# A change to a kernel

A Trainium2 kernel in raw Bass. Each change is traced through the code before it is run; then its result is given, and at the end why.

## The inputs

From the reference program:

~~~python
D_MODEL = 1024
BATCH = 1
SEQ = 256
DEPTH = 1
N_META = 16
BLOCK = 128
WINDOW = 128
ATTN_PAD = BLOCK - N_META
ATTN_WIDTH = D_MODEL // 2
HEAD_DIM = 64
N_Q_HEADS = ATTN_WIDTH // HEAD_DIM
N_KV_HEADS = 2
GQA = N_Q_HEADS // N_KV_HEADS
KV_WIDTH = N_KV_HEADS * HEAD_DIM
SSM_WIDTH = D_MODEL - ATTN_WIDTH
SSM_CH = 16
SSM_GROUPS = SSM_WIDTH // SSM_CH
SSM_STATE = 64
DT_MIN = 0.001
DT_MAX = 0.1
IN_WIDTH = ATTN_WIDTH + 2 * KV_WIDTH + SSM_WIDTH
PEER_HEADS = 8
PEER_N_KEYS = 128
PEER_EXPERTS = PEER_N_KEYS * PEER_N_KEYS
PEER_TOPK = 16
PEER_DK = 256
PEER_HALF = PEER_DK // 2
PEER_CHUNK = 256
NORM_EPS = 1e-6
MASK_VALUE = -1e30
DEPTH_2 = 2
A_HEADS = D_MODEL // (2 * HEAD_DIM)
B_HEADS = D_MODEL // (4 * HEAD_DIM)
C_HEADS = D_MODEL // (2 * HEAD_DIM)
D_HEADS = D_MODEL // (2 * HEAD_DIM)
D_KV_HEADS = D_HEADS // 4
A_W = A_HEADS * HEAD_DIM
B_W = B_HEADS * 2 * HEAD_DIM
C_W = C_HEADS * HEAD_DIM
D_W = D_HEADS * HEAD_DIM
D_KV_W = D_KV_HEADS * HEAD_DIM
MOBA_TOPK = 3
def setup_inputs(seed=0):
    out = dict(first_inputs(seed))
    for name, value in second_inputs(seed + 1).items():
        if name != "x":
            out[name + "_2"] = value
    return out
def setup_inputs(seed=0):
    import zlib
    import numpy as np
    out = dict(_drawn_inputs(seed))
    spreads = {}
    factors = {'q_norm_g': 3.518,
     'k_norm_g': 3.047,
     'attn_sinks': 38.056,
     'ssm_a_re': 8.0,
     'ssm_glu_b': 5.324,
     'attn_out_g': 3.241,
     'ssm_out_g': 3.164,
     'norm2_g': 3.062,
     'qkn_e_2': 6.618,
     'lam_e_2': 3.998,
     'subln_e_2': 4.211,
     'ln_o_2': 3.708,
     'qkn_o_2': 8.0,
     'phi_pe_2': 7.138}
    for name, (base, spread) in spreads.items():
        noise = np.random.default_rng([zlib.crc32(name.encode()), seed]).standard_normal(out[name].shape)
        drawn = base * np.exp(spread * noise) if base else spread * noise
        out[name] = jnp.asarray(drawn.astype(out[name].dtype))
    for name, factor in factors.items():
        out[name] = (out[name] * factor).astype(out[name].dtype)
    return out
~~~

## The kernel

This version passes the check below. Parts that the changes do not touch are left out, as marked.

~~~python
from contextlib import ExitStack
import numpy as np
import concourse.bass as bass
from concourse import mybir
ALU = mybir.AluOpType
ACT = mybir.ActivationFunctionType
AX = mybir.AxisListType
F32 = mybir.dt.float32
U32 = mybir.dt.uint32
P = 128
D = 1024
KT = D // P
SEQ = 256
QT = SEQ // P
META = 16
TOK = META + SEQ
DH = 64
W_HEADS = 8
EPS = 1e-6
MASKED = 1e30
# ... lines 21 to 24 left out
SC = 16
SN = 64
ST = SG * SN // P
PH = 8
NKEY = 128
TOPK = 16
# ... lines 31 to 58 left out
class Weights:
    def __init__(self, nc, ctx, dram):
        self.ring = ctx.enter_context(nc.sbuf_tensor("w_ring", [P, RING, KT, CHUNK], F32))
        self.loaded = [ctx.enter_context(nc.semaphore(f"w_loaded{i}")) for i in range(RING)]
        self.used = ctx.enter_context(nc.semaphore("w_used"))
        self.dram = dram
# ... lines 65 to 77 left out
    def at(self, i, k, a, b):
        return self.ring[:, i % RING, k, a:b]
class Signal:
    def __init__(self, sem):
        self.sem, self.base, self.added = sem, 0, 0
    def add(self, n=1):
        self.added += n
        return self.sem, n
    def at(self, n):
        return self.sem, self.base + n
    def close(self):
        self.base, self.added = self.base + self.added, 0
class Chain:
    def __init__(self, eng, sem):
        self.eng, self.sem, self.n = eng, sem, 0
    def step(self, ins):
        self.mark(ins)
        self.wait()
    def mark(self, ins):
        self.n += 1
        ins.then_inc(*self.sem.add())
    def wait(self):
        self.eng.wait_ge(*self.sem.at(self.n))
def bc(ap, n):
    return ap.unsqueeze(2).to_broadcast([ap.shape[0], ap.shape[1], n])
def bm(ap, n):
    return ap.unsqueeze(1).to_broadcast([ap.shape[0], n, ap.shape[1]])
# ... lines 105 to 108 left out
class Stage:
    def __init__(self, nc, name, core):
        self.nc, self.name, self.core = nc, name, core
        self.ctx = ExitStack()
        self.open = []
    def sb(self, name, shape, dt=F32):
        return self.ctx.enter_context(self.nc.sbuf_tensor(f"{self.name}_{name}", shape, dt))
    def sem(self, name):
        if name not in self.core.signals:
            self.core.signals[name] = Signal(self.core.enter_context(self.nc.semaphore(name)))
        self.open.append(self.core.signals[name])
        return self.open[-1]
# ... lines 121 to 127 left out
def norm_transpose(nc, core, name, t, src, gain, groups, weights, freed, meta=None, first=None):
# ... lines 129 to 134 left out
    with Stage(nc, name, core) as s:
# ... lines 136 to 140 left out
        summed, mean, root, normed, turned, placed, vchain, achain = (
            s.sem(x) for x in ("summed", "mean", "root", "normed", "turned", "placed", "vchain", "achain"))
        with nc.Block(no_gpsimd_drain=True) as block:
# ... lines 144 to 161 left out
            def _(dve):
# ... lines 163 to 175 left out
                for n, (a, rows, _, i) in enumerate(parts):
                    if groups:
# ... lines 178 to 183 left out
                        for g in range(G):
                            ins = dve.tensor_scalar(xn[0:rows, i, g * w:(g + 1) * w], a[:, g * w:(g + 1) * w],
                                                    rstd[0:rows, i * G + g:i * G + g + 1], None, ALU.mult)
                            ins.then_inc(*normed.add())
# ... lines 188 to 191 left out
            def _(pe):
                for n, (a, rows, _, i) in enumerate(parts):
                    if groups:
                        pe.wait_ge(*normed.at(G * (n + 1)))
                    for h in range(2):
# ... lines 197 to 199 left out
                        for k in range(4):
                            x = xn[0:rows, i, :] if groups else a
                            c = (4 * h + k) * P
                            ins = pe.transpose(t.PS[u % 4][:, k * P:k * P + rows], x[:, c:c + P],
                                               t.ident[0:rows, 0:rows])
                        ins.then_inc(*turned.add())
class HeadNorms:
    def __init__(self, s, groups):
# ... lines 208 to 213 left out
        self.squared, self.mean, self.root = s.sem("h_squared"), s.sem("h_mean"), s.sem("h_root")
        self.steps = s.sem("h_steps")
# ... lines 216 to 231 left out
        ch = self.chain
# ... lines 233 to 244 left out
def project(nc, core, name, t, jobs, weights, freed, loads=(), ahead=None, norms=(), spans=None):
    with Stage(nc, name, core) as s:
        summed, out_v, out_a, landed = (s.sem(x) for x in ("summed", "out_v", "out_a", "landed"))
# ... lines 248 to 256 left out
        with nc.Block(no_gpsimd_drain=True) as block:
            @block.sync
            def _(sp):
                for dst, src in loads:
                    sp.dma_start(dst, src).then_inc(*landed.add(16))
                weights.load_until(sp, freed)
                if loads:
                    sp.wait_ge(*landed.at(16 * len(loads)))
            @block.tensor
            def _(pe):
                for i, (pairs, rows, width, _, _, chunk, last) in enumerate(jobs):
# ... lines 268 to 272 left out
                    for k, (a, b) in enumerate(pairs):
                        ins = pe.matmul(t.PS[i % 6][0:rows, 0:width], a, b, start=k == 0, stop=k == n - 1)
                    ins.then_inc(*summed.add())
# ... lines 276 to 293 left out
            def _(act):
                if ahead_a is not None:
                    ahead_a(act)
                for i, (_, rows, width, dst, kind, _, _) in enumerate(jobs):
                    if not on_v[i]:
                        act.wait_ge(*summed.at(i + 1))
                        act.activation(dst, t.PS[i % 6][0:rows, 0:width], ACT.Copy).then_inc(*out_a.add())
# ... lines 301 to 311 left out
def head_norm(nc, core, name, t, parts, weights, freed, ready=()):
    with Stage(nc, name, core) as s:
        total = sum(a.shape[1] for a, _ in parts)
# ... lines 315 to 320 left out
        squared, mean, root, normed, turned, placed, vchain = (
            s.sem(x) for x in ("squared", "mean", "root", "normed", "turned", "placed", "vchain"))
# ... lines 323 to 328 left out
        with nc.Block(no_gpsimd_drain=True) as block:
# ... lines 330 to 347 left out
            def _(dve):
# ... lines 349 to 359 left out
                def scale(n):
# ... lines 361 to 389 left out
            def _(pe):
                nd = 0
                for i, (n, heads, _, _, _) in enumerate(turns):
# ... lines 393 to 401 left out
                    pe.transpose(t.PS[i % 6][:, 0:rows], x, t.ident[0:rows, 0:rows]).then_inc(*turned.add())
def attention(nc, core, name, t, units, outs, weights, freed, bias, sinks=None, twice=None):
    NU = len(units)
    R = 3
    with Stage(nc, name, core) as s:
# ... lines 407 to 411 left out
        den = s.sb("den", [P, NU])
        dsk = s.sb("dsk", [P, NU])
        rden = s.sb("rden", [P, NU])
        pt = s.sb("pt", [P, 2, 3, P])
        scored, least, expd, sunk, counted, turned, placed, mixed, written, vch = (
            s.sem(x) for x in ("scored", "least", "expd", "sunk", "counted", "turned", "placed", "mixed",
# ... lines 418 to 425 left out
        with nc.Block(no_gpsimd_drain=True) as block:
# ... lines 427 to 430 left out
            def _(pe):
                def scores(i):
# ... lines 433 to 436 left out
                    for n, (k, _) in enumerate(keys):
                        w = k.shape[1]
                        ins = pe.matmul(t.PS[i % 2][:, c:c + w], q, k, start=True, stop=True)
                        c += w
                    ins.then_inc(*scored.add())
                def turn(i):
                    pe.wait_ge(*(counted if twice is not None else expd).at(i + 1))
# ... lines 444 to 446 left out
                    for n, (k, _) in enumerate(units[i][1]):
                        w = k.shape[1]
                        ins = pe.transpose(t.PS[2 + i % 2][0:w, n * P:(n + 1) * P], pc[:, i % R, c:c + w],
                                           t.ident[:, :])
                        c += w
                    ins.then_inc(*turned.add())
                def mix(i):
                    _, keys, _, o, (c0, c1) = units[i]
                    pe.wait_ge(*placed.at(i + 1))
                    for n, (k, v) in enumerate(keys):
                        w = k.shape[1]
                        ins = pe.matmul(t.PS[4 + o][:, c0:c1], pt[0:w, i % 2, n, :], v, start=n == 0,
                                        stop=n == len(keys) - 1)
                    ins.then_inc(*mixed.add())
# ... lines 461 to 468 left out
            def _(dve):
                ch = Chain(dve, vch)
                def low(i):
# ... lines 472 to 474 left out
                    if i >= R:
                        dve.wait_ge(*expd.at(i - R + 1))
# ... lines 477 to 479 left out
                def count(i):
                    w = sum(k.shape[1] for k, _ in units[i][1])
                    dve.wait_ge(*expd.at(i + 1))
                    if i >= R:
                        dve.wait_ge(*turned.at(i - R + 1))
                    dve.tensor_tensor_reduce(pc[:, i % R, 0:w], pr[:, i % R, 0:w], twice(i), 1.0, 0.0,
                                             ALU.mult, ALU.add, den[:, i:i + 1]).then_inc(*counted.add())
# ... lines 487 to 503 left out
                def out(o):
                    dst, rows = outs[o]
                    a, b = first_u[o], last[o] + 1
                    dve.wait_ge(*expd.at(b))
# ... lines 508 to 518 left out
                    dve.tensor_tensor(dst, ps, bc(rden[:, a:b], w), ALU.mult).then_inc(*written.add())
# ... lines 520 to 530 left out
            def _(act):
                for i in range(NU):
# ... lines 533 to 537 left out
                    act.activation(pr[:, i % R, 0:w], sb_[:, i % R, 0:w], ACT.Exp, bias=mn[:, i:i + 1],
                                   scale=-1.0, **kw).then_inc(*expd.add())
                    if sinks is not None:
                        act.activation(dsk[:, i:i + 1], sinks(i), ACT.Exp, bias=mn[:, i:i + 1],
                                       scale=-1.0).then_inc(*sunk.add())
class SsmTables:
# ... lines 544 to 549 left out
    def work(self, s):
# ... lines 551 to 553 left out
        dt_, th, mag, nr, ni, den, u1, u2, frac, kk = (self.dt, self.th, self.mag, self.nr, self.ni, self.den,
                                                       self.u1, self.u2, self.frac, self.kk)
        dts, turns_out, sines, tch = (s.sem(x) for x in ("dts", "turns_out", "sines", "tch"))
# ... lines 557 to 586 left out
        def scalar(act):
# ... lines 588 to 591 left out
            act.activation(SIN[:, :, :], wv[:, :, :], ACT.Sin, scale=6.283185).then_inc(*sines.add())
            act.activation(COS[:, :, :], COS[:, :, :], ACT.Sin, bias=t.col("halfpi"),
                           scale=-6.283185).then_inc(*sines.add())
        return vector, scalar
def ssm(nc, core, t, tb, weights, freed):
    with Stage(nc, "ssm", core) as s:
# ... lines 598 to 601 left out
        diagd = s.sb("diagd", [P, 4, P])
# ... lines 603 to 611 left out
        loaded, coefs, vch, driven, rotated, added, scanned, turned_v, turned_p, summed = (
            s.sem(x) for x in ("loaded", "coefs", "vch", "driven", "rotated", "added",
                               "scanned", "turned_v", "turned_p", "summed"))
        geld, zturned, zplaced, gated, biased, sigd = (
            s.sem(x) for x in ("geld", "zturned", "zplaced", "gated", "biased", "sigd"))
        with nc.Block(no_gpsimd_drain=True) as block:
            @block.sync
            def _(sp):
                for a, b in ((br, "b_re"), (bi, "b_im"), (cr, "c_re"), (ci, "c_im")):
                    sp.dma_start(a[:, :, :], t.dram[b]).then_inc(*loaded.add(16))
# ... lines 622 to 625 left out
            def _(act):
                for q in range(QT):
                    act.wait_ge(*summed.at(ST + 1))
                    act.activation(z[:, q, :], t.PS[4 + q][:, :], ACT.Gelu).then_inc(*geld.add())
# ... lines 630 to 633 left out
            def _(dve):
# ... lines 635 to 680 left out
                for q in range(QT):
                    dve.wait_ge(*zturned.at(q + 1))
                    dve.tensor_copy(zT[:, :, q * P:(q + 1) * P],
                                    t.PS[q][:, :].rearrange("p (k m) -> p k m", k=4)).then_inc(*zplaced.add())
                for q in range(QT):
                    dve.wait_ge(*gated.at(q + 1))
                    dve.tensor_tensor(gl[:, q, :], t.PS[2 + q][:, :], t.row("glu_b"), ALU.add).then_inc(*biased.add())
# ... lines 688 to 712 left out
            def _(pe):
                pe.wait_ge(*loaded.at(16 * 5))
                pe.wait_ge(*coefs.at(1))
                for q in range(QT):
                    for a in range(4):
                        ins = pe.matmul(t.PS[4 + q][:, a * P:(a + 1) * P],
                                        t.uT[:, a, META + q * P:META + (q + 1) * P], diagd[:, a, :],
                                        start=a == 0, stop=a == 3, skip_group_check=True)
                ins.then_inc(*summed.add())
                def drive(j):
# ... lines 723 to 725 left out
                    pe.matmul(t.PS[2 * b][:, 0:TOK], br[:, j, :], t.uT[:, j // 4, :], start=True, stop=True)
                    pe.matmul(t.PS[2 * b + 1][:, 0:TOK], bi[:, j, :], t.uT[:, j // 4, :], start=True,
                              stop=True).then_inc(*driven.add())
                def out(j):
# ... lines 730 to 734 left out
                    for q in range(QT):
                        for x, c in ((0, cpr), (1, cnr), (2, cni), (3, cni)):
                            ins = pe.matmul(t.PS[4 + q][:, 2 * SC * j:2 * SC * (j + 1)],
                                            g4[:, b, x, q * P:(q + 1) * P], c[:, j, :], start=False,
                                            stop=x == 3, skip_group_check=True)
                    ins.then_inc(*summed.add())
# ... lines 741 to 745 left out
                for q in range(QT):
                    pe.wait_ge(*geld.at(q + 1))
                    for k in range(4):
                        ins = pe.transpose(t.PS[q][:, k * P:(k + 1) * P], z[:, q, k * P:(k + 1) * P], t.ident[:, :])
                    ins.then_inc(*zturned.add())
                for q in range(QT):
                    pe.wait_ge(*zplaced.at(q + 1))
                    for k in range(4):
                        ins = pe.matmul(t.PS[2 + q][:, :], zT[:, k, q * P:(q + 1) * P], glu_w[:, k, :],
                                        start=k == 0, stop=k == 3)
# ... lines 756 to 762 stand in the diff
        qT = s.sb("qT", [P, 2, 2, SEQ])
        queried, qcopied, scored_k, scopied, keys_in, landed = (
            s.sem(x) for x in ("queried", "qcopied", "scored_k", "scopied", "keys_in", "landed"))
        ahead_v, ahead_a = ahead(s)
        v = s.sb("v", [P, 2, TOPK])
        iu = s.sb("iu", [P, 2, TOPK], U32)
        fi = s.sb("fi", [P, 2, TOPK])
        rest = s.sb("rest", [P, TOPK * TOPK])
        cand = s.sb("cand", [P, TOPK, TOPK])
        sc = s.sb("sc", [P, 2, TOPK])
        cu = s.sb("cu", [P, TOPK], U32)
        cab = s.sb("cab", [P, 2, TOPK], U32)
        cf = s.sb("cf", [P, 2, TOPK])
        eq = s.sb("eq", [P, 2, TOPK, TOPK])
        e = s.sb("e", [P, 2, TOPK])
        ef = s.sb("ef", [P, TOPK])
        idx = s.sb("idx", [P, NI, TOPK], U32)
        nm = s.sb("nm", [P, NI])
        ex = s.sb("ex", [P, NI, TOPK])
        den = s.sb("den", [P, NI])
# ... lines 783 to 802 stand in the diff
                sp.wait_ge(*landed.at(16 * len(loads)))
            @block.vector
            def _(dve):
                ch = Chain(dve, vch)
                def top16(vals, inds, x, n):
                    r = rest[:, 0:n]
                    ch.step(dve.max(vals[:, 0:8], x))
                    ch.mark(dve.max_index(inds[:, 0:8], vals[:, 0:8], x))
                    ch.step(dve.match_replace(r, vals[:, 0:8], x, -3.0e38))
                    ch.step(dve.max(vals[:, 8:16], r))
                    ch.step(dve.max_index(inds[:, 8:16], vals[:, 8:16], r))
                def best_keys(it, side):
                    q, h = divmod(it, PH)
                    dve.wait_ge(*scopied.at(QT * (h + 1)))
                    top16(v[:, side, :], iu[:, side, :], S[:, q, 2 * h + side, :], NKEY)
                def best_pairs(it):
                    ch.mark(dve.tensor_copy(fi[:, :, :], iu[:, :, :]))
                    ch.step(dve.tensor_tensor(cand[:, :, :], bc(v[:, 0, :], TOPK), bm(v[:, 1, :], TOPK), ALU.add))
                    if it >= 2:
                        dve.wait_ge(*expd.at(it - 1))
                    scs = sc[:, it % 2, :]
                    top16(scs, cu[:, :], cand[:, :, :].rearrange("p a b -> p (a b)"), TOPK * TOPK)
                def expert_numbers(it):
                    scs = sc[:, it % 2, :]
                    ch.mark(dve.tensor_scalar(nm[:, it:it + 1], scs[:, 0:1], -1.0, None, ALU.mult))
                    ch.mark(dve.tensor_scalar(cab[:, 0, :], cu[:, :], 4, None, ALU.logical_shift_right))
                    ch.step(dve.tensor_scalar(cab[:, 1, :], cu[:, :], 15, None, ALU.bitwise_and))
                    ch.step(dve.tensor_copy(cf[:, :, :], cab[:, :, :]))
                    for side in range(2):
                        ch.step(dve.tensor_tensor(eq[:, side], bc(cf[:, side, :], TOPK), bm(t.row("iota16"), TOPK),
                                                  ALU.is_equal))
                        ch.step(dve.tensor_tensor(eq[:, side], eq[:, side], bm(fi[:, side, :], TOPK), ALU.mult))
                    ch.step(dve.tensor_reduce(e[:, :, :], eq[:, :, :, :], AX.X, ALU.add))
# ... lines 836 to 842 stand in the diff
                        part(it)
                def dot(it):
                    q = it // PH
                    for k in range(TOPK):
                        n = it * TOPK + k
                        dve.wait_ge(*ul[n % RU].at(16 * (n // RU + 1)))
                        dve.tensor_tensor_reduce(ur[:, n % RU, :], ur[:, n % RU, :], t.HN[:, q, :], 1.0, 0.0, ALU.mult,
# ... lines 850 to 872 stand in the diff
                def weigh(it):
                    act.wait_ge(*chosen.at(it + 1))
                    act.activation(ex[:, it, :], sc[:, it % 2, :], ACT.Exp, bias=nm[:, it:it + 1],
                                   accum_out=den[:, it:it + 1]).then_inc(*expd.add())
                def copy_scores(h):
                    for side in range(2):
                        act.wait_ge(*queried.at(2 * h + side + 1))
                        if h >= 2:
                            act.wait_ge(*scored_k.at(QT * (h - 1)))
                        act.activation(qT[:, h % 2, side, :], t.PS[4 + side][:, 0:SEQ],
                                       ACT.Copy).then_inc(*qcopied.add())
                    for q in range(QT):
                        act.wait_ge(*scored_k.at(QT * h + q + 1))
                        act.activation(S[:, q, 2 * h:2 * h + 2, :],
                                       t.PS[6 + q][:, 0:2 * NKEY].rearrange("p (a b) -> p a b", a=2),
                                       ACT.Copy).then_inc(*scopied.add())
                ahead_a(act)
                copy_scores(0)
                copy_scores(1)
                weigh(0)
                copy_scores(2)
                for it in range(NI):
                    if it + 3 < PH:
                        copy_scores(it + 3)
                    if it + 1 < NI:
# ... lines 898 to 910 stand in the diff
                    n = it * TOPK + k
                    if k == 0:
                        pool.wait_ge(*chosen.at(it + 1))
                    if n >= RU:
                        pool.wait_ge(*dotted.at(n - RU + 1))
                    pool.indirect_dma_start(ur[:, n % RU, :], None, t.dram["peer_u"],
                                            bass.IndirectOffsetOnAxis(ap=idx[:, it, k:k + 1], axis=0)
# ... lines 918 to 927 stand in the diff
                for it in range(NI):
                    for k in range(TOPK):
                        if it + 1 < NI:
                            rows_u(it + 1, k)
                        rows_v(it, k)
            @block.tensor
            def _(pe):
                def scores(h):
                    i = FIRST["w_query"] + h // PER
                    weights.wait(pe, i)
                    if h:
                        pe.wait_ge(*qcopied.at(2 * h))
                    for side in range(2):
                        c = (2 * (h % PER) + side) * P
                        for k in range(KT):
                            ins = pe.matmul(t.PS[4 + side][:, 0:SEQ], weights.at(i, k, c, c + P), t.XT[:, k, META:],
                                            start=k == 0, stop=k == KT - 1)
                        ins.then_inc(*queried.add())
                    if h % PER == PER - 1:
                        pe.wait_ge(*queried.at(2 * h + 2))
                        pe.sem_inc(weights.used, 1)
                    pe.wait_ge(*qcopied.at(2 * h + 2))
                    if h:
                        pe.wait_ge(*scopied.at(QT * h))
                    for q in range(QT):
                        for side in range(2):
                            ins = pe.matmul(t.PS[6 + q][:, side * NKEY:(side + 1) * NKEY],
# ... lines 955 to 976 stand in the diff
        ob = s.sb("ob", [P, QT * 4, 2 * DH])
        sq = s.sb("sq", [P, QT * 4, 2 * DH])
        ss, rt, rs = (s.sb(x, [P, QT * 4]) for x in ("ss", "rt", "rs"))
        ld = s.sb("ld", [P, 2, DH])
        le = s.sb("le", [P, 4])
        sgz, lams, lexp, vch, squared, mean, root = (
            s.sem(x) for x in ("sgz", "lams", "lexp", "vch", "squared", "mean", "root"))
        with nc.Block(no_gpsimd_drain=True) as block:
            @block.sync
            def _(sp):
                weights.load_until(sp, freed)
# ... lines 988 to 998 left out
            def _(dve):
                ch = Chain(dve, vch)
# ... lines 1001 to 1013 left out
                ch.step(dve.reciprocal(rs[:, :], rt[:, :]))
                ch.step(dve.tensor_scalar(rs[:, :], rs[:, :], 1.0 - LAM_INIT, None, ALU.mult))
                ch.step(dve.tensor_tensor(ob[:, :, :], ob[:, :, :], bc(rs[:, :], 2 * DH), ALU.mult))
                ch.step(dve.tensor_tensor(ob[:, :, :], ob[:, :, :], bm(t.row("subln"), QT * 4), ALU.mult))
# ... lines 1018 to 1022 left out
def odd_gates(nc, core, t, pj, branches, weights, freed):
    with Stage(nc, "ogate", core) as s:
# ... lines 1025 to 1027 left out
        opened, vch = s.sem("opened"), s.sem("vch")
        with nc.Block(no_gpsimd_drain=True) as block:
            @block.sync
            def _(sp):
                weights.load_until(sp, freed)
# ... lines 1033 to 1053 left out
def compress(nc, core, t, pj, ck, weights, freed):
    NC = 15
    with Stage(nc, "cmp", core) as s:
# ... lines 1057 to 1063 left out
        loaded, doubled, turned, placed, hidden, pcopied, active, done, vch = (
            s.sem(x) for x in ("loaded", "doubled", "turned", "placed", "hidden", "pcopied", "active", "done",
                               "vch"))
        with nc.Block(no_gpsimd_drain=True) as block:
            @block.sync
            def _(sp):
                sp.dma_start(w1[:, :, :, :], t.dram["phi_w1"]).then_inc(*loaded.add(16))
                sp.dma_start(w2[:, :, :], t.dram["phi_w2"]).then_inc(*loaded.add(16))
                sp.dma_start(pe_t[:, :, :], t.dram["phi_pe"]).then_inc(*loaded.add(16))
                weights.load_until(sp, freed)
            @block.vector
            def _(dve):
# ... lines 1076 to 1091 left out
                dve.tensor_copy(pcol[:, :], t.PS[4][:, 0:2]).then_inc(*pcopied.add())
# ... lines 1093 to 1095 left out
            def _(pe):
                pe.wait_ge(*doubled.at(1))
                for i in range(QT * 4):
# ... lines 1099 to 1101 left out
                    pe.transpose(t.PS[i % 4][:, 0:P], dbl[:, q, a].rearrange("p x d -> p (x d)"),
                                 t.ident[:, :]).then_inc(*turned.add())
                pe.wait_ge(*loaded.at(48))
                for x in range(2):
                    for j in range(16):
                        ins = pe.matmul(t.PS[4][:, x:x + 1], w1[:, x, j, :], pe_t[:, x, j:j + 1],
                                        start=j == 0, stop=j == 15)
                ins.then_inc(*hidden.add())
                pe.wait_ge(*placed.at(2 * QT * 4))
                for x in range(2):
                    for j in range(16):
                        rhs = KC[:, 2 * x:2 * x + 2, 2 * j:2 * j + 16 * (NC - 1) + 1:16]
                        ins = pe.matmul(t.PS[5][:, x * 2 * NC:(x + 1) * 2 * NC].rearrange("p (h n) -> p h n", h=2),
                                        w1[:, x, j, :], rhs, start=j == 0, stop=j == 15)
                ins.then_inc(*hidden.add())
                pe.wait_ge(*active.at(2))
                for x in range(2):
                    for h in range(2):
                        ins = pe.matmul(t.PS[6][0:NC, (2 * x + h) * DH:(2 * x + h + 1) * DH],
                                        hid[:, x, h * NC:(h + 1) * NC], w2[:, x, :], start=True, stop=True)
                ins.then_inc(*done.add())
# ... lines 1123 to 1136 left out
def build(nc, dram, out):
    t = Tensors()
    t.dram = dram
    with Core() as core:
        def sb(name, shape, dt=F32):
            return core.enter_context(nc.sbuf_tensor(name, shape, dt))
        t.PS = [core.enter_context(nc.psum_tensor(f"bank{i}", [P, 512], F32)) for i in range(8)]
        t.ident = sb("ident", [P, P])
# ... lines 1145 to 1149 left out
        t.bias = sb("alibi", [P, 8, 2 * P])
        t.window = sb("window", [P, 2 * P + META])
# ... lines 1152 to 1157 left out
        def save(src):
            saved = core.enter_context(nc.semaphore("saved"))
            with nc.Block(no_gpsimd_drain=True) as block:
                @block.sync
                def _(sp):
                    sp.dma_start(out.rearrange("(q p) d -> p q d", p=P), src).then_inc(saved, 16)
                    sp.wait_ge(saved, 16)
        with Stage(nc, "load", core) as s1:
            xm = s1.sb("xm", [META, D])
            with nc.Block(no_gpsimd_drain=True) as block:
                @block.sync
                def _(sp):
                    sp.dma_start(xm[:, :], dram["meta_tokens"]).then_inc(toks[2], 16)
                    for q in range(QT):
                        sp.dma_start(t.X[:, q, :], dram["x"][q * P:(q + 1) * P, :]).then_inc(toks[q], 16)
                    w.load_until(sp, 0)
                @block.scalar
                def _(act):
                    for a, n in ((t.ident[:, :], "ident"), (t.cols[:, :], "cols")):
                        act.dma_start(a, dram[n]).then_inc(base, 16)
                    for a, n in ((t.rows[:, :], "rows"), (t.window[:, :], "window")):
                        act.dma_start(a, dram[n]).then_inc(late, 16)
# ... lines 1180 to 1205 left out
                    QTt = s2.sb("QT", [P, 4, SEQ])
# ... lines 1207 to 1236 left out
        with Stage(nc, "px", core) as s1:
            t.HN = s1.sb("HN", [P, QT, D])
            S = s1.sb("S", [P, QT, 2 * PH, NKEY])
            norm_transpose(nc, core, "n3", t, t.X, "norm2", 1, w, 5)
            hss, hrt = s1.sb("hss", [P, QT]), s1.sb("hrt", [P, QT])
            def tokens_normed(st):
                hn_sum, hn_root, hn_steps = (st.sem(x) for x in ("hn_sums", "hn_roots", "hn_steps"))
# ... lines 1244 to 1280 left out
        alibi = lambda i, s=lambda h: h: t.bias[:, s(i % 8), P:] if i < 8 else t.bias[:, s(i % 8), :]
        f = FIRST["w_in_e"]
        norm_transpose(nc, core, "n4", t, t.X, "ln_e", 1, w, f)
        with Stage(nc, "ev", core) as s1:
# ... lines 1285 to 1296 left out
            with Stage(nc, "ev2", core) as s2:
# ... lines 1298 to 1301 left out
                attention(nc, core, "a3", t,
# ... lines 1303 to 1305 left out
                          w, f + 8, lambda i: alibi(i, lambda h: 2 * (h // 2) + 1))
# ... lines 1307 to 1311 left out
        with Stage(nc, "od", core) as s1:
# ... lines 1313 to 1317 left out
            with Stage(nc, "od1", core) as s2:
# ... lines 1319 to 1321 left out
                attention(nc, core, "a4", t,
                          causal(T[0], T[1], pj, lambda h: 1024 + h * DH, 512, lambda q, h: q, hcols),
                          [(t.mixed[:, q, 0:512].rearrange("p (h d) -> p h d", d=DH), None) for q in range(QT)],
                          w, f + 8, alibi)
            with Stage(nc, "od2", core) as s2:
# ... lines 1327 to 1344 left out
                attention(nc, core, "a5", t, both, outs, w, f + 8, lambda i: alibi(i % 16))
# ... lines 1346 to 1354 left out
        save(t.X[:, :, :])
def constants():
    f = np.float32
    p = np.arange(P)[:, None]
    c = np.arange(2 * P)[None, :]
    dist = p + P - c
    slopes = 2.0 ** -np.arange(1, 9)
    alibi = np.where(dist[:, None, :] >= 0, slopes[None, :, None] * dist[:, None, :], MASKED)
    window = np.concatenate([np.where((dist >= 0) & (dist < 128), 0.0, MASKED), np.zeros((P, META))], 1)
    count = (dist >= 0) * ((dist <= 128).astype(int) + (dist % 4 == 0) + (dist % 16 == 0))
# ... lines 1365 to 1371 stand in the diff
    cols = np.zeros((P, NCOLS), f)
    rows = np.zeros(NROWS, f)
    def col(name, a):
        cols[:, slice(*COLS[name])] = a
    tiles = lambda a: np.asarray(a).reshape(-1, P).T
    col("norm1", tiles(i["norm1_g"][0]))
    col("mix", tiles(np.concatenate([i["attn_out_g"][0], i["ssm_out_g"][0]])))
    col("ln_e", tiles(i["ln_e_2"][0]))
    col("ln_o", tiles(i["ln_o_2"][0]))
    col("norm2", tiles(i["norm2_g"][0]))
    twice = lambda a: np.concatenate([a, a], -1).T
# ... lines 1383 to 1386 left out
    col("lr", i["ssm_a_re"][0].reshape(ST, P).T)
    col("li", i["ssm_a_im"][0].reshape(ST, P).T)
    col("logdt", np.repeat(i["ssm_log_dt"][0], SN).reshape(ST, P).T)
    col("ssm_d", tiles(i["ssm_d"][0]))
    col("cmp_row", (np.arange(P) >= 31).astype(f)[:, None])
    col("halfpi", f(np.pi / 2))
    for name, a in (("norm2", i["norm2_g"][0]), ("subln", i["subln_e_2"][0]), ("sinks", i["attn_sinks"][0]),
                    ("glu_b", i["ssm_glu_b"][0]), ("lam", i["lam_e_2"][0].reshape(-1)),
                    ("time", np.arange(TOK)), ("iota16", np.arange(16))):
        rows[slice(*ROWS[name])] = a
    bpad = {n: np.zeros((P, ST, P), f) for n in ("b_re", "b_im")}
    cpad = {n: np.zeros((P, ST, 2 * SC), f) for n in ("c_re", "c_im")}
    for g in range(SG):
        j, h = divmod(g, 2)
# ... lines 1401 to 1405 left out
    return {
# ... lines 1407 to 1410 left out
        "keys": i["peer_sub_keys"][0].transpose(3, 0, 1, 2).reshape(P, 2 * PH, NKEY),
        "phi_w1": i["phi_w1_2"][0].reshape(2, 16, P, P).transpose(2, 0, 1, 3),
        "phi_w2": i["phi_w2_2"][0].transpose(1, 0, 2),
        "phi_pe": i["phi_pe_2"][0].reshape(2, 16, P).transpose(2, 0, 1),
        "cols": cols, "rows": np.broadcast_to(rows, (P, NROWS)), **bpad, **cpad, **constants(),
    }
def kernel(**inputs):
    import concourse.bacc as bacc
    from concourse.bass_utils import run_bass_kernel_spmd
    arrays = {k: np.ascontiguousarray(a) for k, a in layout({k: np.asarray(a) for k, a in inputs.items()}).items()}
    nc = bacc.Bacc("TRN2", target_bir_lowering=False, num_devices=1)
    dram = {k: nc.dram_tensor(f"in_{k}", a.shape, mybir.dt.from_np(a.dtype), kind="ExternalInput").ap()
            for k, a in arrays.items()}
    out = nc.dram_tensor("out", (SEQ, D), F32, kind="ExternalOutput").ap()
    build(nc, dram, out)
    r = run_bass_kernel_spmd(nc, [{f"in_{k}": a for k, a in arrays.items()}], core_ids=[0])
    return r.results[0]["out"].reshape(1, SEQ, D)
~~~

## The check

Each version is built for the chip and then run in the instruction-level simulator with its race detector on. The run must end, and the outputs must be finite and agree with the reference within bounds. A version can fail by a data race, a semaphore race, a deadlock, NaN or inf, wrong values, a read of memory that it has not written, or a refusal by the build. The simulator fills memory that was never written with NaN and refuses most reads of bytes that still belong to an earlier tile.

## Change 1, to the kernel above

~~~diff
--- before.py
+++ after.py
@@ -756,7 +756,7 @@
                     ins.then_inc(*gated.add())
 def peer(nc, core, t, S, weights, freed, loads, ahead):
     NI = QT * PH
-    RU, RV, RD = 7, 7, 3
+    RU, RV = 7, 7
     PER = CHUNK // (2 * P)
     with Stage(nc, "peer", core) as s:
         keys = s.sb("keys", [P, 2 * PH, NKEY])
@@ -783,20 +783,30 @@
         rden = s.sb("rden", [P, NI])
         dots = s.sb("dots", [P, NI, TOPK])
         A = s.sb("A", [P, NI, TOPK])
-        diag = s.sb("diag", [P, RD, P])
+        relay = s.sb("relay", [P, 2 * P + 16])
+        turn_to, group_of = relay[:, 0:P].rearrange("p (t k) -> p t k", k=TOPK), relay[:, P:P + 16]
+        spread = relay[:, P + 16:].rearrange("p (r m) -> p r m", r=4)
+        wi = s.sb("wi", [P, 8, TOPK])
+        wa = s.sb("wa", [P, 8, TOPK])
+        idxT = s.sb("idxT", [P, NI, 16], U32)
+        AT = s.sb("AT", [P, 16])
+        stat = s.sb("stat", [P, 4, 4, 32])
         ur = s.sb("ur", [P, RU, D])
         vr = s.sb("vr", [P, RV - QT, D])
         def vslot(n):
             i = n % RV
             return vr[:, i, :] if i < RV - QT else t.mixed[:, i - (RV - QT), :]
-        vch, chosen, expd, dotted, geld, acted, diagd, spent, total = (
-            s.sem(x) for x in ("vch", "chosen", "expd", "dotted", "geld", "acted", "diagd", "spent", "total"))
+        vch, chosen, expd, dotted, geld, spent, total = (
+            s.sem(x) for x in ("vch", "chosen", "expd", "dotted", "geld", "spent", "total"))
+        masked_i, relayed_i, renumbered, masked_a, relayed_a, spread_out = (
+            s.sem(x) for x in ("masked_i", "relayed_i", "renumbered", "masked_a", "relayed_a", "spread_out"))
         ul = [s.sem(f"u_loaded{i}") for i in range(RU)]
         vl = [s.sem(f"v_loaded{i}") for i in range(RV)]
         with nc.Block(no_gpsimd_drain=True) as block:
             @block.sync
             def _(sp):
                 sp.dma_start(keys[:, :, :], t.dram["keys"]).then_inc(*keys_in.add(16))
+                sp.dma_start(relay[:, :], t.dram["relay"]).then_inc(*keys_in.add(16))
                 weights.load_until(sp, freed)
                 for dst, src in loads:
                     sp.dma_start(dst, src).then_inc(*landed.add(16))
@@ -836,7 +846,27 @@
                     ch.step(dve.scalar_tensor_tensor(ef[:, :], e[:, 0, :], float(NKEY), e[:, 1, :], ALU.mult,
                                                      ALU.add))
                     dve.tensor_copy(idx[:, it, :], ef[:, :]).then_inc(*chosen.add())
+                    dve.tensor_tensor(wi[:, :, :], turn_to, bm(ef[:, :], 8), ALU.mult).then_inc(*masked_i.add())
                     dve.wait_ge(*chosen.at(it + 1))
+                    dve.wait_ge(*masked_i.at(it + 1))
+                def renumber(it):
+                    dve.wait_ge(*relayed_i.at(it + 1))
+                    dve.tensor_copy(idxT[:, it, :], t.PS[2 if it < 6 else 6][:, 0:16]).then_inc(*renumbered.add())
+                def weights_of(it):
+                    dve.wait_ge(*expd.at(it + 1))
+                    ch.step(dve.reciprocal(rden[:, it:it + 1], den[:, it:it + 1]))
+                    dve.wait_ge(*geld.at(it + 1))
+                    ch.step(dve.scalar_tensor_tensor(A[:, it, :], A[:, it, :], rden[:, it:it + 1], ex[:, it, :],
+                                                     ALU.mult, ALU.mult))
+                    dve.tensor_tensor(wa[:, :, :], turn_to, bm(A[:, it, :], 8), ALU.mult).then_inc(*masked_a.add())
+                def spread_weights(it):
+                    dve.wait_ge(*relayed_a.at(it + 1))
+                    ch.step(dve.tensor_copy(AT[:, :], t.PS[3 if it < 6 else 7][:, 0:16]))
+                    if it:
+                        dve.wait_ge(*spent.at(TOPK * it))
+                    for j in range(4):
+                        ins = dve.tensor_tensor(stat[:, j], spread, bc(AT[:, 4 * j:4 * j + 4], 32), ALU.mult)
+                    ins.then_inc(*spread_out.add())
                 choice = [lambda it: best_keys(it, 0), lambda it: best_keys(it, 1), best_pairs, expert_numbers]
                 def choose(it):
                     for part in choice:
@@ -850,23 +880,28 @@
                                                  ALU.add, dots[:, it, k:k + 1]).then_inc(*dotted.add())
                         if k % 4 == 2 and it + 2 < NI:
                             choice[k // 4](it + 2)
-                    dve.wait_ge(*expd.at(it + 1))
-                    ch.step(dve.reciprocal(rden[:, it:it + 1], den[:, it:it + 1]))
-                    dve.wait_ge(*geld.at(it + 1))
-                    dve.scalar_tensor_tensor(A[:, it, :], A[:, it, :], rden[:, it:it + 1], ex[:, it, :], ALU.mult,
-                                             ALU.mult).then_inc(*acted.add())
+                        if k == 0 and it:
+                            if it + 1 < NI:
+                                renumber(it + 1)
+                            weights_of(it - 1)
+                        if k == 1 and it:
+                            spread_weights(it - 1)
                 def finish(q):
                     dve.wait_ge(*spent.at((q + 1) * PH * TOPK))
                     for c in range(2):
                         dve.tensor_tensor(t.X[:, q, c * 512:(c + 1) * 512], t.PS[2 * q + c][:, :],
                                           t.X[:, q, c * 512:(c + 1) * 512], ALU.add).then_inc(*total.add())
                 ahead_v(dve)
-                choose(0)
-                choose(1)
+                dve.wait_ge(*keys_in.at(32))
+                for it in range(2):
+                    choose(it)
+                    renumber(it)
                 for it in range(NI):
                     dot(it)
                     if it == PH:
                         finish(0)
+                weights_of(NI - 1)
+                spread_weights(NI - 1)
                 finish(1)
             @block.scalar
             def _(act):
@@ -898,13 +933,6 @@
                         weigh(it + 1)
                     act.wait_ge(*dotted.at(TOPK * (it + 1)))
                     act.activation(A[:, it, :], dots[:, it, :], ACT.Gelu).then_inc(*geld.add())
-                    act.wait_ge(*acted.at(it + 1))
-                    for k in range(TOPK):
-                        n = it * TOPK + k
-                        if n >= RD:
-                            act.wait_ge(*spent.at(n - RD + 1))
-                        act.activation(diag[:, n % RD, :], t.ident[:, :], ACT.Copy,
-                                       scale=A[:, it, k:k + 1]).then_inc(*diagd.add())
             @block.gpsimd
             def _(pool):
                 def rows_u(it, k):
@@ -918,10 +946,13 @@
                                             ).then_inc(*ul[n % RU].add(16))
                 def rows_v(it, k):
                     n = it * TOPK + k
+                    g = 4 * (k % 4) + k // 4
+                    if k == 0:
+                        pool.wait_ge(*renumbered.at(it + 1))
                     if n >= RV:
                         pool.wait_ge(*spent.at(n - RV + 1))
                     pool.indirect_dma_start(vslot(n), None, t.dram["peer_v"],
-                                            bass.IndirectOffsetOnAxis(ap=idx[:, it, k:k + 1], axis=0)
+                                            bass.IndirectOffsetOnAxis(ap=idxT[:, it, g:g + 1], axis=0)
                                             ).then_inc(*vl[n % RV].add(16))
                 for k in range(TOPK):
                     rows_u(0, k)
@@ -955,22 +986,43 @@
                                             qT[:, h % 2, side, q * P:(q + 1) * P], keys[:, 2 * h + side, :],
                                             start=True, stop=True)
                         ins.then_inc(*scored_k.add())
-                pe.wait_ge(*keys_in.at(16))
+                def relay_numbers(it):
+                    pe.wait_ge(*masked_i.at(it + 1))
+                    if it:
+                        pe.wait_ge(*renumbered.at(it))
+                    if it == 6:
+                        pe.wait_ge(*scopied.at(QT * PH))
+                    pe.matmul(t.PS[2 if it < 6 else 6][:, 0:16], wi[:, :, :].rearrange("p t k -> p (t k)"), group_of, start=True,
+                              stop=True).then_inc(*relayed_i.add())
+                def relay_weights(it):
+                    pe.wait_ge(*masked_a.at(it + 1))
+                    if it:
+                        pe.wait_ge(*spread_out.at(it))
+                    pe.matmul(t.PS[3 if it < 6 else 7][:, 0:16], wa[:, :, :].rearrange("p t k -> p (t k)"), group_of, start=True,
+                              stop=True).then_inc(*relayed_a.add())
+                pe.wait_ge(*keys_in.at(32))
                 scores(0)
                 scores(1)
                 scores(2)
+                relay_numbers(0)
+                relay_numbers(1)
                 for it in range(NI):
                     q = it // PH
                     if it + 3 < PH:
                         scores(it + 3)
+                    if it + 2 < NI:
+                        relay_numbers(it + 2)
+                    relay_weights(it)
+                    pe.wait_ge(*spread_out.at(it + 1))
                     for k in range(TOPK):
                         n = it * TOPK + k
-                        pe.wait_ge(*diagd.at(n + 1))
+                        r, j = divmod(k, 4)
                         pe.wait_ge(*vl[n % RV].at(16 * (n // RV + 1)))
                         for c in range(2):
-                            ins = pe.matmul(t.PS[2 * q + c][:, :], diag[:, n % RD, :],
+                            ins = pe.matmul(t.PS[2 * q + c][32 * j:32 * j + 32, :], stat[:, j, r, :],
                                             vslot(n)[:, c * 512:(c + 1) * 512],
-                                            start=n % (PH * TOPK) == 0, stop=n % (PH * TOPK) == PH * TOPK - 1)
+                                            start=it % PH == 0 and r == 0, stop=it % PH == PH - 1 and r == 3,
+                                            skip_group_check=True)
                         ins.then_inc(*spent.add())
 def even_gates(nc, core, t, pj, o3, weights, freed):
     with Stage(nc, "egate", core) as s:
@@ -1365,7 +1417,12 @@
     qpos = (np.arange(QT)[None, :, None, None] * P + np.arange(P)[:, None, None, None])
     cend = (np.arange(15) * 16 + 31)[None, None, None, :]
     cb = np.where(cend <= qpos, slopes[None, None, :, None] * (qpos - cend), MASKED)
-    return {"ident": np.eye(P, dtype=f), "alibi": alibi.astype(f), "window": window.astype(f),
+    lane = np.arange(P)
+    turn_to = (lane[:, None] % 8 == lane[None, :] // TOPK).astype(f)
+    group_of = (lane[:, None] // 8 == np.arange(16)[None, :]).astype(f)
+    spread = (np.arange(32)[None, None, :] == 8 * np.arange(4)[None, :, None] + lane[:, None, None] // TOPK).astype(f)
+    relay = np.concatenate([turn_to, group_of, spread.reshape(P, P)], 1)
+    return {"ident": np.eye(P, dtype=f), "relay": relay, "alibi": alibi.astype(f), "window": window.astype(f),
             "count": count.astype(f), "cbias": cb.astype(f)}
 def layout(i):
     f = np.float32
~~~

### Trace

**Step 1: the hunks.**
- Constants: `RD` goes.
- Buffers and semaphores: `diag` goes. `relay`, `wi`, `wa`, `idxT`, `AT` and `stat` arrive. `acted` and `diagd` go, and six semaphores arrive. A second DMA adds 16 to `keys_in`.
- DVE: `expert_numbers` also writes `wi`. New `renumber`, `weights_of` and `spread_weights` read banks 2/3, later 6/7. The tail of `dot` moves into the next trip.
- DVE main: a `keys_in` wait, `renumber` after each `choose`, and a final `weights_of`/`spread_weights`.
- ACT: the diagonal loop and its waits go.
- Pool: `rows_v` indexes with `idxT` column `g`.
- PE: two relay matmuls per trip, then 32-row output matmuls.
- Host: the `relay` constant.

**Step 2: does the regrouping compute the same sum?** `relay` has 128+16+128 = 272 columns, equal to `2 * P + 16`, in the same order as the slices. The relay gives out[m,g] = sum over p of wi[p,m]·group_of[p,g]. `turn_to` keeps p%8 == m//16 and `group_of` keeps p//8 == g. Hence lane m = 16t+c of column g holds the number for token 8g+t, choice c. `g = 4 * (k % 4) + k // 4` with `r, j = divmod(k, 4)` is 4j+r. `stat[:, j, r, m]` is AT[lane, 4j+r] where m == 8r + lane//16, so its output row is 32j+8r+t = 8g+t. For k=6, r=1, j=2, g=9: tokens 72 to 79, rows 64+8 onward. This agrees, and all 16 groups are covered once. Each relayed value is one number plus products with zero, and expert numbers stay below 16384.

**Step 3: shapes and operands.** `bm(ef, 8)` is [P,8,16], like `turn_to`. `bc(AT[:, 4j:4j+4], 32)` is [P,4,32], like `spread` and `stat[:, j]`. The DVE copy from PSUM to U32 writes SBUF, and it has one PSUM input. The output matmul has K=128, M=32, N=512, one bank. Output starts are 0, 32, 64 and 96, all of which the Trainium skill's tensor-engine page lists as column tile positions. How the builder derives the tile is not visible here.

**Step 4: accumulation bits.** Could a start wipe a neighbour? The PSUM page says that a start clears the bank on only the quadrants written. For it=0, k=0..3 have r=0 and j=0..3, so every quadrant of each bank starts once. k=4 onward accumulates. At it=8 the same happens in banks 2 and 3. Stops fall at it=7 and 15, r=3. No later start lands in a live quadrant: relays use banks 2/3 only for numbers below 6, and 6/7 afterwards.

**Step 5: bank handovers.** `relay_numbers(6)` is issued in PE trip 4, after `scores(7)`. It waits `renumbered.at(6)` and `scopied.at(16)`, so ACT has left both banks 6 and 7. `relay_weights(6)` follows in trip 6 and waits `spread_out.at(6)`, so DVE's read of bank 3 is over. Accumulation enters banks 2/3 at it=8, behind both. Consecutive relays wait for `renumbered.at(it)` or `spread_out.at(it)`, whose increments follow the PSUM copy. `finish(0)` reads banks 0/1 after `spent` 128, while PE can only be writing 2, 3, 6 or 7. Bank sharing is ordered.

**Step 6: reuse of SBUF.**
- `wi`: `expert_numbers(it+2)` runs at k=14 of `dot(it)`. `renumber(it+1)` at k=0 has already waited `relayed_i.at(it+2)`. For it=0, `renumber(1)` precedes the loop.
- `wa`: `weights_of(it)` comes after `spread_weights(it-1)`, which waited `relayed_a.at(it)`.
- `stat`: trip it waits `spent.at(16*it)`, so all matmuls of the previous trip have read it. PE waits `spread_out.at(it+1)` before reading; the increment is on the last of four in-order DVE writes.
- `AT`: `ch.step` orders its write before the four readers. The later overwrite waits `relayed_a.at(it + 1)`, and PE's relay matmul that raises it has waited `spread_out.at(it)`, the increment of the last reader.
- `idxT`: a separate row block per trip; Pool waits `renumbered.at(it+1)` at k=0.
- `A`: written by ACT, then `geld`, then a chained DVE step before `wa`.
- `relay`: DVE and PE both wait 32, the full sum of the two transfers, so a mixed partial count cannot release them.

**Step 7: removed ACT waits.** ACT's removed waits on `acted` and `spent` protected only `A` scaling and `diag`. Remaining ACT work has its own waits: `queried`, `scored_k`, `chosen` and `dotted`. `sc` is guarded by `expd.at(it - 1)`. Running ahead exposes no unguarded buffer.

**Step 8: startup deadlock?** DVE `choose(0)` raises `chosen` 1 before `renumber(0)` blocks. ACT's `weigh(0)` therefore passes, then `copy_scores(2)` runs, so PE finishes `scores(2)` and reaches `relay_numbers(0)`. `choose(1)` needs `scopied` 4, already given, and `relay_numbers(1)` needs `renumbered` 1. This closes.

**Step 9: trip 0 and 1.** PE trip 0 needs `masked_i` 3, raised at `dot(0)` k=14. `relay_weights(0)` needs `masked_a` 1 from `dot(1)` k=0. Has Pool issued those rows? Rows_u for n=16 and 17 need `dotted` 10 and 11. Only `rows_v` n=7 needs `spent` 1, and it comes after `rows_u(1,7)`. DVE can therefore reach k=1, raise `spread_out` 1, and PE spends. PE's last v row of trip 0 follows `rows_u` n=31, which needs `dotted` 25, that is `dot(1,8)`. Before k=8 DVE needs `relayed_i` 3, `relayed_a` 1 and `scopied` 8, all raised before PE's trip-0 output matmuls. `scopied` 8 comes from ACT's `copy_scores(3)`.

**Step 10: middle and last trips.** In trip 4, PE's `relay_numbers(6)` wants `scopied` 16. ACT trip 4 starts with `copy_scores(7)`, after Gelu 3, which needs only `dotted` 64. `masked_i` 7 comes at `dot(4,14)`, whose u rows follow v rows of trip 3, already spendable. `spread_weights(it)` in `dot(it+1)` wants `spent` 16·it, whose matmuls need `spread_out` it, already raised. At it=14, `renumber(15)` is last, matching relays 0 to 15. For 15, ACT gives `geld` 16 after `dotted` 256, the final calls raise `masked_a` 16 and `spread_out` 16 behind `spent` 240, and `finish(1)` waits 256. No cycle appears.

**Step 11: space.** Added: 1088+512+512+1024+64+2048 = 5248 bytes; removed 1536; growth 3712 per partition. `RING` and `CHUNK` stand in omitted lines, so no total can be formed. Semaphores grow by a net four; the unseen total cannot be counted either.

**Step 12: weighing.** Values, banks, reuse and progress all close. The riskiest new access is overwriting `stat` under PE, closed by `dve.wait_ge(*spent.at(TOPK * it))`. What remains is a build refusal over space or over an output at partition 96, neither shown by the printed lines. The forecast is that the version should pass.

Verdict before the run: it passes the check (chance of passing: 82 in 100).

### Result

The version passed the check. It also gave the right result on a Trainium2 chip.

## Why change 1 passed

A near version failed with a data race:

~~~text
RaceCondition: Single-core race (core 0)
WRITE(peer_wi) without proper synchronization with prior op READ(peer_wi) which is PE instruction #540, but this WRITE is only synchronized with PE instructions through #539.
Prior Instruction I-5867 :  PE Matmult wait:S[renumbered]>=1 out=[dt.float32@bank2_set:[[512, 128], [1, 16]]] in=[dt.float32@peer_relay_set+128:[[272, 128], [1, 16]], dt.float32@peer_wi_set:[[128, 128], [1, 128]]] start_tensor_calc=True stop_tensor_calc=True tile_size=(128, 128) tile_position=(0, 0)  update:S[relayed_i]++1
[cut]
~~~

From that version to this one:

~~~diff
--- before.py
+++ after.py
@@ -896,6 +896,5 @@
                 for it in range(2):
                     choose(it)
-                    if it == 0:
-                        renumber(it)
+                    renumber(it)
                 for it in range(NI):
                     dot(it)
~~~

The easiest place to break was `wi`. It has one slot, DVE rewrites it for every number, and PE reads it as matmul weights. Program order does not order two engines, so DVE must know that PE's read of number n is complete, here by `relayed_i`, before it writes number n+1. That rule comes from the code and the message.

Number 1 is written after `renumber(0)`, which waits `relayed_i` 1. Number 2 is written at k=14 of `dot(0)`. In that trip `if k == 0 and it:` is false, so no `renumber` runs. Only the `renumber(1)` before the main loop covers it, with `dve.wait_ge(*relayed_i.at(it + 1))`, value 2. From trip 1 on, `renumber(it + 1)` at k=0 waits `relayed_i` it+2 before k=14 writes number it+2.

The near version guards the call with `if it == 0:`, so `renumber(1)` is missing. Its message names PE #540, which reads `peer_wi` into bank 2 and waits `renumbered` >= 1. That is `relay_numbers(1)`. The later `peer_wi` write was ordered only through #539. The writing instruction is cut, but it is likely number 2's multiply in `dot(0)`.

By the printed waits that version would also stall: `relay_numbers(2)` needs `renumbered` 2 and `renumber(2)` needs `relayed_i` 3 (not run).

The trace in hindsight. The forecast was right. Step 6 decided it: "For it=0, renumber(1) precedes the loop" is the order that the near version loses. It leaves out number 1, which `renumber(0)` covers.

Step 1 is false in saying that `weights_of` is among those that "read banks 2/3": it touches only SBUF.

Step 11 rested on left-out lines; its 5248, 1536 and 3712 recount correctly. The pass settles its space and semaphore doubts, and the doubt about output tiles in steps 3 and 12.

To carry over. When a single-slot buffer is written by one engine and read by another, and the wait that frees it sits in a call skipped on the first loop trip, check that a call before the loop waits for the last reader ahead of that trip's write.
